# A change to a kernel

A Trainium2 kernel in Tile. Each change is traced through the code before it is run; then its result is given, and at the end why.

## The inputs

From the reference program:

~~~python
D_MODEL = 1024
BATCH = 1
SEQ = 256
DEPTH = 2
PLE_DIM = 256
HEAD_DIM = 64
DIFF_HEADS = 4
DIFF_QK = 2 * HEAD_DIM
DIFF_V = 2 * HEAD_DIM
FOX_HEADS = 4
FOX_DIM = HEAD_DIM
RET_HEADS = 4
RET_DIM = HEAD_DIM
WA = DIFF_HEADS * DIFF_V
WB = FOX_HEADS * FOX_DIM
WC = RET_HEADS * RET_DIM
MIX_WIDTH = WA + WB + WC
IN_SIZES = (DIFF_HEADS * DIFF_QK, DIFF_HEADS * DIFF_QK, WA, WB, WB, WB, FOX_HEADS, WC, WC, WC, WC)
IN_COLS = sum(IN_SIZES)
Q_BLOCK = 128
RET_CHUNK = 128
RET_THETA = 10000.0
D_FF_DENSE = 2816
N_EXPERTS = 8
TOP_K = 2
D_FF_EXPERT = 3584
N_DENSE = (DEPTH + 1) // 2
N_MOE = DEPTH // 2
EPS = 1e-6
NEG_INF = -1e30
kernel_name = "hymba_diff_fox_retnet_moe_trunk"
_drawn_inputs = setup_inputs
def setup_inputs(seed: int = 0) -> dict:
    key = jax.random.key(seed)
    ks = jax.random.split(key, 26)
    f32 = jnp.float32
    def nrm(k, shape, scale):
        return jax.random.normal(k, shape, f32) * scale
    def gain(k, shape):
        return 1.0 + 0.05 * jax.random.normal(k, shape, f32)
    return {
        "x": nrm(ks[0], (BATCH, SEQ, D_MODEL), 1.0),
        "p": nrm(ks[1], (DEPTH, BATCH, SEQ, PLE_DIM), 1.0),
        "norm_mix": gain(ks[2], (DEPTH, D_MODEL)),
        "w_in": nrm(ks[3], (DEPTH, D_MODEL, IN_COLS), D_MODEL ** -0.5),
        "b_forget": 3.0 + 0.5 * jax.random.normal(ks[4], (DEPTH, FOX_HEADS), f32),
        "lambda_q1": nrm(ks[5], (DEPTH, HEAD_DIM), 0.1),
        "lambda_k1": nrm(ks[6], (DEPTH, HEAD_DIM), 0.1),
        "lambda_q2": nrm(ks[7], (DEPTH, HEAD_DIM), 0.1),
        "lambda_k2": nrm(ks[8], (DEPTH, HEAD_DIM), 0.1),
        "diff_subln": gain(ks[9], (DEPTH, DIFF_V)),
        "ret_gn": gain(ks[10], (DEPTH, WC)),
        "w_out": nrm(ks[11], (DEPTH, MIX_WIDTH, D_MODEL), MIX_WIDTH ** -0.5),
        "norm_ffn": gain(ks[12], (DEPTH, D_MODEL)),
        "dense_w_gate": nrm(ks[13], (N_DENSE, D_MODEL, D_FF_DENSE), D_MODEL ** -0.5),
        "dense_w_up": nrm(ks[14], (N_DENSE, D_MODEL, D_FF_DENSE), D_MODEL ** -0.5),
        "dense_w_down": nrm(ks[15], (N_DENSE, D_FF_DENSE, D_MODEL), D_FF_DENSE ** -0.5),
        "router": nrm(ks[16], (N_MOE, D_MODEL, N_EXPERTS), D_MODEL ** -0.5),
        "moe_w_gate": nrm(ks[17], (N_MOE, N_EXPERTS, D_MODEL, D_FF_EXPERT), D_MODEL ** -0.5),
        "moe_w_up": nrm(ks[18], (N_MOE, N_EXPERTS, D_MODEL, D_FF_EXPERT), D_MODEL ** -0.5),
        "moe_w_down": nrm(ks[19], (N_MOE, N_EXPERTS, D_FF_EXPERT, D_MODEL), D_FF_EXPERT ** -0.5),
        "ple_norm": gain(ks[20], (DEPTH, D_MODEL)),
        "ple_gate": nrm(ks[21], (DEPTH, D_MODEL, D_MODEL), D_MODEL ** -0.5),
        "ple_proj": nrm(ks[22], (DEPTH, PLE_DIM, D_MODEL), PLE_DIM ** -0.5),
        "final_norm": gain(ks[23], (D_MODEL,)),
    }
def setup_inputs(seed=0):
    import zlib
    import numpy as np
    out = dict(_drawn_inputs(seed))
    spreads = {}
    factors = {'ple_norm': 4.411}
    for name, (base, spread) in spreads.items():
        noise = np.random.default_rng([zlib.crc32(name.encode()), seed]).standard_normal(out[name].shape)
        drawn = base * np.exp(spread * noise) if base else spread * noise
        out[name] = __import__('jax').numpy.asarray(drawn.astype(out[name].dtype))
    for name, factor in factors.items():
        out[name] = (out[name] * factor).astype(out[name].dtype)
    return out
~~~

## The kernel

This version passes the check below. Parts that the changes do not touch are left out, as marked.

~~~python
import math
from contextlib import ExitStack
import numpy as np
import concourse.bass as bass
import concourse.tile as tile
from concourse import mybir
from concourse.bass import ds
from concourse._compat import with_exitstack
FT = mybir.dt.float32
FR = mybir.dt.float32r
I32 = mybir.dt.int32
AF = mybir.ActivationFunctionType
OP = mybir.AluOpType
PSUM = bass.MemoryType.PSUM
D = 1024
S = 256
NT = 2
KD = D // 128
DEPTH = 2
PLE = 256
FD = 2816
FE = 3584
NE = 8
CAP = 128
EPS = 1e-6
NEG = -1e30
QA, KA, VA, QB, KB, VB, FB, QC, KC, VC, GC, END = 0, 512, 1024, 1536, 1792, 2048, 2304, 2308, 2564, 2820, 3076, 3332
_WIDTHS = [("ident", 128), ("mask", 384), ("tri", 128), ("cos", 256), ("sin", 256), ("decay", 4 * 256),
           ("slots", 128), ("below", 64), ("crow", 3), ("experts", 8)]
_AT = {}
# ... lines 31 to 34 left out
NCONST = _n
WMAX = 8 * 260
def _constants():
    c = np.zeros((128, NCONST), np.float32)
    def put(name, a):
        lo, hi = _AT[name]
        c[:, lo:hi] = np.asarray(a, np.float64).reshape(128, hi - lo)
# ... lines 42 to 76 left out
def hymba_trunk(ctx: ExitStack, tc: tile.TileContext, A: dict, out: bass.AP, stop=None, cap=CAP, dump=None):
    nc = tc.nc
    V, G, ACT, PE = nc.vector, nc.gpsimd, nc.scalar, nc.tensor
    pool = lambda name, bufs=1, **k: ctx.enter_context(tc.tile_pool(name=name, bufs=bufs, **k))
    scoped = lambda name, bufs=1, side="left": tc.tile_pool(name=name, bufs=bufs, side=side, reuse_waits="tile")
    cp = pool("consts")
    small = pool("small", 4)
    psum = pool("psum", 4, space=PSUM)
    gp = pool("gains", 1)
    def mmtile():
        return psum.tile([128, 512], FT, name="mm", tag="mm")
    def aux():
        return psum.tile([128, 512], FT, name="aux", tag="aux")
    h = cp.tile([128, NT, D], FT, name="h")
    ident = cp.tile([128, 128], FT, name="ident")
    mhalf = cp.tile([128, 8], FT, name="mhalf")
    G.memset(mhalf, -0.5)
    ones = cp.tile([128, 128], FT, name="ones")
    G.memset(ones, 1.0)
    C = {}
    def load(t, src):
        nc.sync.dma_start(t, src)
        return t
    def const(name, p):
        lo, hi = _AT[name]
        C[name] = load(p.tile([128, hi - lo], FT, name="c_" + name), A["consts"][:, lo:hi])
        return C[name]
    def bcast(row, n, p, name, **k):
        return load(p.tile([128, n], FT, name=name, **k),
                    bass.AP(tensor=row.tensor, offset=row.offset, ap=[[0, 128], [1, n]]))
    HALF = (slice(0, 512), slice(512, 1024))
    def load_x(t):
        for n in range(2):
            load(h[:, t, HALF[n]], A["x"][0, t * 128:(t + 1) * 128, HALF[n]])
    g_row = gp.tile([128, D], FT, name="gain")
    load(g_row[0:1], A["norm_mix"][0:1])
    load_x(0)
    load(ident, A["consts"][:, _AT["ident"][0]:_AT["ident"][1]])
    gain_0 = [aux() for n in range(2)]
    for n in range(2):
        PE.matmul(gain_0[n], ones[0:1], g_row[0:1, HALF[n]], start=True, stop=True)
    work = pool("work", 1)
    class Ring:
        def __init__(self, p, raw, parts):
            self.p, self.raw, self.parts = p, raw, parts
            self.more, self.n = None, 0
        def widen(self, p, raw):
            self.more, self.extra, self.n = p, raw, 0
        def fetch(self, src, nk, n, pieces=1):
            p, bufs = self.p, self.raw
            if self.more is not None:
                at, all_ = self.n % (self.raw + self.extra), self.raw + self.extra
                if (at + 1) * self.extra // all_ > at * self.extra // all_:
                    p, bufs = self.more, self.extra
                self.n += 1
            r = p.tile([128, WMAX], FT, name="raw", tag="raw", bufs=bufs)
            v = r[:, :nk * n].rearrange("p (k n) -> p k n", k=nk)
            w = src.rearrange("(k p) n -> p k n", p=128)
            for j in range(pieces):
                k = slice(j * nk // pieces, (j + 1) * nk // pieces)
                load(v[:, k], w[:, k])
            return v, nk, n
        def unit(self, src, nk=None, n=None):
            v, nk, n = self.fetch(src, nk, n) if not isinstance(src, tuple) else src
            m = nk // 2
            hs, ls = [], []
            for k in (slice(0, m), slice(m, nk)):
                hi, lo = (self.p.tile([128, WMAX // 2], FR, name=z, tag=z, bufs=self.parts)[:, :m * n]
                          .rearrange("p (k n) -> p k n", k=m) for z in ("whi", "wlo"))
                self.split = (ACT.copy(hi, v[:, k]),
                              V.tensor_tensor(lo, v[:, k], hi.bitcast(FT), op=OP.subtract))
                hs.append(hi)
                ls.append(lo)
            return hs, ls
    def mm(o, a, b, start, stop):
        return PE.matmul(o, a, b, start=start, stop=stop, skip_group_check=True)
    def steps(o, unit, ks, cut, x, r, x_first, start, stop):
        ks = list(ks)
        m = len(ks) // 2
        todo = []
        for z, (wh, wl) in enumerate(zip(*unit)):
            for w, xs in ((wh, x), (wl, x[:1])):
                for j in range(m):
                    for y in xs:
                        todo.append((cut(w, j), y[:, ks[z * m + j], r]))
        for n, (w, y) in enumerate(todo):
            a, b = (y, w) if x_first else (w, y)
            last = mm(o, a, b, start and n == 0, stop and n == len(todo) - 1)
        return last
    def tok_mm(o, x, ks, unit, n0, n, t, start, stop):
        r = slice(t * 128, (t + 1) * 128)
        return steps(o, unit, ks, lambda w, j: w[:, j, n0:n0 + n], x, r, True, start, stop)
    def col_mm(o, x, ks, unit, c0, start, stop):
        steps(o, unit, ks, lambda w, j: w[:, j, c0:c0 + 128], x, slice(0, S), False, start, stop)
    def split(hi, lo, src):
        ACT.copy(hi, src)
        V.tensor_tensor(lo, src, hi.bitcast(FT), op=OP.subtract)
    def rsqrt_mean(ss, n, scale=1.0):
        v = small.tile([128, 8], FT, name="rs_v")
        r = small.tile([128, 8], FT, name="rs_r")
        G.tensor_scalar(v[:, :n], ss, scale, EPS, op0=OP.mult, op1=OP.add)
        G.tensor_tensor(r[:, :n], v[:, :n], mhalf[:, :n], op=OP.pow)
        return r
    sums = {}
    def squares(t, n):
        if t not in sums:
            sums[t] = small.tile([128, 2], FT, name="rms_ss")
        sq = work.tile([128, 512], FT, name="sq")
        ACT.activation(sq, h[:, t, HALF[n]], AF.Square, accum_out=sums[t][:, n:n + 1])
    def add_h(t, n, a):
        V.tensor_tensor(h[:, t, HALF[n]], h[:, t, HALF[n]], a, op=OP.add)
        squares(t, n)
    def rms_scale(t):
        ss = sums.pop(t)
        tot = small.tile([128, 1], FT, name="rms_tot")
        G.tensor_tensor(tot, ss[:, 0:1], ss[:, 1:2], op=OP.add)
        return rsqrt_mean(tot, 1, 1.0 / D)
    def rms_rows(t, g, o, done=None):
        r = rms_scale(t)
        for n in range(2):
            gn = g[n] if isinstance(g, list) else g[:, HALF[n]]
            V.scalar_tensor_tensor(o[:, HALF[n]], h[:, t, HALF[n]], r[:, :1], gn, op0=OP.mult, op1=OP.mult)
            if done:
                done(n)
    def turn(src, x, t, k0=0, n=4):
        ps = aux()
        for j in range(n):
            PE.transpose(ps[:, j * 128:(j + 1) * 128], src[:, j * 128:(j + 1) * 128], ident)
        v = ps[:, :n * 128].rearrange("p (k n) -> p k n", k=n)
        r = slice(t * 128, (t + 1) * 128)
        split(x[0][:, k0:k0 + n, r], x[1][:, k0:k0 + n, r], v)
    def gain(row):
        return bcast(row, D, gp, "gain")
    def new_x(p):
        xh = p.tile([128, KD, S], FR, name="xh", tag="xh")
        xl = p.tile([128, KD, S], FR, name="xl", tag="xl")
        return xh, xl
    def norm_turned(p, xnp, g):
        x = new_x(p)
        for t in range(NT):
            xn = xnp.tile([128, D], FT, name="xn", tag="xn")
            rms_rows(t, g, xn, lambda n: turn(xn[:, HALF[n]], x, t, 4 * n))
        return x
    KS = (4, 6, 0, 2)
    def mixer(i, ring, xp, xnp, mp, wk, first=None):
# ... lines 222 to 225 left out
        K = {}
        def tok_chunks(*chunks):
# ... lines 228 to 237 left out
            for t in range(NT):
                for n, evict, us in work:
# ... lines 240 to 242 left out
                    evict(t, ps)
        def constants(c0):
            if c0 == QC:
                if i == 0:
                    const("tri", cp)
                K["crow"] = const("crow", mp)
                K["cos"], K["sin"] = const("cos", mp), const("sin", mp)
                K["mask"] = const("mask", mp)
                K["decay"] = const("decay", mp)
            elif c0 == VC:
                K["rgn"] = bcast(A["ret_gn"][i], 256, mp, "rgn")
                diff_lambda()
        def col_half(c0, o, half):
            u = ring.unit(win[:, c0 + half * 256:c0 + half * 256 + 256], 8, 256)
            for j in range(2):
                ps = mmtile()
                col_mm(ps[:, :S], x, range(8), u, j * 128, True, True)
                ACT.copy(o[:, 2 * half + j], ps[:, :S])
        otok = [xnp.tile([128, D], FT, name="xn", tag="xn") for t in range(NT)]
        def softmax_head(q, k, s, extra=None):
# ... lines 263 to 267 left out
            nz = wk.tile([128, 384], FT, name="nz")
            nm = small.tile([128, 2], FT, name="nm")
# ... lines 270 to 272 left out
            e = wk.tile([128, 384], FT, name="e", bufs=6)
# ... lines 274 to 277 left out
        def turn_w(w):
            ps = aux()
            for j in range(3):
                PE.transpose(ps[:, j * 128:(j + 1) * 128], w[:, j * 128:(j + 1) * 128], ident)
            wt = wk.tile([128, 384], FT, name="wt")
            ACT.copy(wt, ps[:, :384])
            return wt
        def av(o, wt, v, c0, n):
            c = slice(c0, c0 + n)
            mm(o[:, 0], wt[:, :128], v[:, 0, c], True, True)
            mm(o[:, 1], wt[:, 128:256], v[:, 0, c], True, False)
            mm(o[:, 1], wt[:, 256:], v[:, 1, c], False, True)
        va = mp.tile([128, NT, 512], FT, name="va")
        qa = mp.tile([128, 4, S], FT, name="qa")
        ka = mp.tile([128, 4, S], FT, name="ka")
        def diff_lambda():
            lq = mp.tile([128, 4, 64], FT, name="lq")
# ... lines 295 to 299 left out
            ls = small.tile([128, 2], FT, name="ls")
            le = small.tile([128, 2], FT, name="le")
            nlam = mp.tile([128, 1], FT, name="nlam")
            lj = wk.tile([128, 64], FT, name="lj", bufs=1)
# ... lines 304 to 309 left out
        def diff_scores(p):
            s = small.tile([128, 4], FT, name="ds")
# ... lines 312 to 323 left out
        def diff_out(p):
# ... lines 325 to 328 left out
            ss = small.tile([128, 2], FT, name="dss")
            for t in range(NT):
                sq = wk.tile([128, 128], FT, name="sq", bufs=1)
# ... lines 332 to 336 left out
        vb = mp.tile([128, NT, 256], FT, name="vb")
        fb = mp.tile([128, NT, 4], FT, name="fb")
        qkb = mp.tile([128, 4, S], FT, name="qkb")
        def vb_evict(t, ps):
            ACT.copy(vb[:, t], ps[:, :256])
            V.tensor_tensor(fb[:, t], ps[:, 256:260], bf, op=OP.add)
        def fox_rows():
            fz = small.tile([128, NT, 4], FT, name="fz", bufs=1)
            fe = small.tile([128, NT, 4], FT, name="fe", bufs=1)
# ... lines 346 to 351 left out
            sp = wk.tile([128, 2, NT, 4, 32], FT, name="rot_a", bufs=1)
# ... lines 353 to 357 left out
            for z in range(2):
# ... lines 359 to 364 left out
                rh = wk.tile([128, S], FR, name="row_h", bufs=1)
                row = mp.tile([128, S], FR, name=f"row{z}")
                ACT.copy(rh, ps[:, :S])
                rt = wk.tile([128, S], FT, name="row_t", bufs=1)
# ... lines 369 to 371 left out
        def fox_scores(hd):
            r = slice(64 * (hd % 2), 64 * (hd % 2) + 64)
            rr = slice(32 * hd, 32 * hd + 4)
            s = small.tile([128, 2], FT, name="fs", bufs=4)
            e = softmax_head(qkb[r, hd // 2], qkb[r, 2 + hd // 2], s, (K["row", 0][rr], K["row", 1][rr]))
            V.reciprocal(s, s)
            K["e", hd] = e, s
        def fox_out(hd):
            e, s = K.pop(("e", hd))
            wt = turn_w(e)
            ps = aux()
            o = ps[:, :128].rearrange("p (t n) -> p t n", t=NT)
            av(o, wt, vb, hd * 64, 64)
            for t in range(NT):
                V.tensor_scalar(otok[t][:, 512 + hd * 64:576 + hd * 64], o[:, t], s[:, t:t + 1], None, op0=OP.mult)
        qkc = mp.tile([128, 4, S], FT, name="qkc")
        vc = mp.tile([128, NT, 256], FT, name="vc")
        gc = mp.tile([128, NT, 256], FT, name="gc")
        oc = mp.tile([128, NT * 4, 64], FT, name="oc")
        def rotate(t, ps):
# ... lines 392 to 394 left out
            a = wk.tile([128, 2, 4, 64], FT, name="rot_a", bufs=1)
            b = wk.tile([128, 2, 4, 64], FT, name="rot_b", bufs=1)
# ... lines 397 to 408 left out
        def ret_scores(hd):
            dec = K["decay"].rearrange("p (h n) -> p h n", h=4)
            r = slice(64 * (hd % 2), 64 * (hd % 2) + 64)
            q, k = qkc[r, hd // 2], qkc[r, 2 + hd // 2]
            ps = aux()
            mm(ps[:, :256], k[:, :128], q, True, True)
            mm(ps[:, 256:384], k[:, 128:], q[:, 128:], True, True)
            at = wk.tile([128, 384], FT, name="at", bufs=4)
            V.tensor_tensor(at[:, :256], ps[:, :256], dec[:, hd], op=OP.mult)
            V.tensor_tensor(at[:, 256:], ps[:, 256:384], dec[:, hd, :128], op=OP.mult)
            K["at", hd] = at
        def ret_out():
# ... lines 421 to 425 left out
            mu = small.tile([128, 8], FT, name="mu", bufs=1)
# ... lines 427 to 429 left out
            sq = wk.tile([128, 2, 4, 64], FT, name="rot_b", bufs=1).rearrange("p w h d -> p (w h) d")
            ACT.activation(sq, oc, AF.Square)
            va8 = small.tile([128, 8], FT, name="va8", bufs=1)
# ... lines 433 to 438 left out
        def gc_evict(t, ps):
            ACT.activation(gc[:, t], ps[:, :256], AF.Silu)
# ... lines 441 to 470 left out
        tok_chunks((GC, 256, gc_evict))
        ox = new_x(xp)
        def turn_o(k):
            for t in range(NT):
                turn(otok[t][:, k * 128:(k + 2) * 128], ox, t, k, 2)
        turn_o(4)
        diff_out(2)
        turn_o(0)
        for t in range(NT):
            V.tensor_tensor(otok[t][:, 768:], oc[:, 4 * t:4 * t + 4].rearrange("p g n -> p (g n)"), gc[:, t],
                            op=OP.mult)
        turn_o(6)
# ... lines 483 to 485 left out
    def project_out(i, ring, ox, after=None, before=None):
        raws = [ring.fetch(A["w_out"][i][k * 128:(k + 2) * 128, :], 2, D) for k in KS]
        if before:
            before()
        y = [[mmtile() for n in range(2)] for t in range(NT)]
        for k, raw in zip(KS, raws):
            u = ring.unit(raw)
            for t in range(NT):
                for n in range(2):
                    tok_mm(y[t][n], ox, range(k, k + 2), u, n * 512, 512, t, k == KS[0], k == KS[-1])
                    if k == KS[-1]:
                        add_h(t, n, y[t][n])
                        if after:
                            after(t, n)
    def ple_turned(i, p):
        pt = p.tile([128, NT, 2 * PLE], FT, name="ptok", tag="xn")[:, :, :PLE]
        for t in range(NT):
            load(pt[:, t], A["p"][i, 0, t * 128:(t + 1) * 128, :])
        px = p.tile([128, 2, 2, S], FR, name="px", tag="xn")
        px = px[:, 0], px[:, 1]
        for t in range(NT):
            turn(pt[:, t], px, t, 0, 2)
        return px
    def ple_part(pp, px, u, t, n):
        ps = mmtile()
        last = tok_mm(ps, px, range(2), u, n * 512, 512, t, True, True)
        ACT.copy(pp[:, t, HALF[n]], ps)
        return last
    def ple_rows(pp, px, u):
        for t in range(NT):
            for n in range(2):
                ple_part(pp, px, u, t, n)
    def ple(i, ring, xp, xnp, pp, wk):
        g = gain(A["ple_norm"][i])
        x = norm_turned(xp, xnp, g)
        w = A["ple_gate"][i]
        for n in range(2):
            us = [ring.unit(w[kk * 512:(kk + 1) * 512, n * 512:(n + 1) * 512], 4, 512) for kk in range(2)]
            for t in range(NT):
                ps = mmtile()
                for kk in range(2):
                    tok_mm(ps, x, range(4 * kk, 4 * kk + 4), us[kk], 0, 512, t, kk == 0, kk == 1)
                c = slice(n * 512, (n + 1) * 512)
                sg = wk.tile([128, 512], FT, name="ple_sg")
                ACT.activation(sg, ps, AF.Sigmoid)
                V.tensor_tensor(sg, sg, pp[:, t, c], op=OP.mult)
                add_h(t, n, sg)
    def dense(ring, xp, xnp, fp, between):
        g = gain(A["norm_ffn"][0])
        x = norm_turned(xp, xnp, g)
        wg, wu, wd = A["dense_w_gate"][0], A["dense_w_up"][0], A["dense_w_down"][0]
        y = [[aux() for n in range(2)] for t in range(NT)]
        NF = FD // 256
        prev = None
        def down(f, hx):
            u = ring.unit(wd[f * 256:(f + 1) * 256, :], 2, D)
            for t in range(NT):
                for n in range(2):
                    tok_mm(y[t][n], hx, range(2), u, n * 512, 512, t, f == 0, f == NF - 1)
                    if f == NF - 1:
                        add_h(t, n, y[t][n])
        for f in range(NF):
            c = slice(f * 256, (f + 1) * 256)
            ps = [mmtile() for j in range(2)]
            us = [ring.unit(w[:, c], 8, 256) for w in (wg, wu)]
            hx = (fp.tile([128, 2, S], FR, name="hh"), fp.tile([128, 2, S], FR, name="hl"))
            if f == 0:
                for t in range(NT):
                    for z in range(2):
                        tok_mm(ps[t][:, z * 256:(z + 1) * 256], x, range(8), us[z], 0, 256, t, True, True)
            else:
                for z in range(2):
                    for j in range(2):
                        col_mm(ps[j][:, z * 256:(z + 1) * 256], x, range(8), us[z], j * 128, True, True)
            for j in range(2):
                sg = fp.tile([128, S], FT, name="sg")
                ACT.activation(sg, ps[j][:, :256], AF.Silu)
                V.tensor_tensor(sg, sg, ps[j][:, 256:], op=OP.mult)
                if f == 0:
                    turn(sg, hx, j, 0, 2)
                else:
                    split(hx[0][:, j], hx[1][:, j], sg)
            if f > 0:
                down(f - 1, prev)
            prev = hx
        down(NF - 1, prev)
        between()
    def routing(ep, logits, g, below, fill):
        below = below.rearrange("p (e j) -> p e j", e=NE)
        xrow = ep.tile([128, NT, D], FT, name="xrow", bufs=1)
        lg = ep.tile([128, NT, NE], FT, name="lg", bufs=1)
        rank = ep.tile([128, NT, NE], FT, name="rank", bufs=1)
        sel = ep.tile([128, NT, NE], FT, name="sel", bufs=1)
        gate = ep.tile([128, NT, NE], FT, name="gate", bufs=1)
        slot = ep.tile([128, NT, NE], FT, name="slot", bufs=1)
        s1 = ep.tile([128, 4], FT, name="s1", bufs=1)
        rs = ep.tile([128, NT], FT, name="rs", bufs=1)
        def row(t, n):
            V.tensor_tensor(xrow[:, t, HALF[n]], h[:, t, HALF[n]], g[:, HALF[n]], op=OP.mult)
        for t in range(NT):
            l = lg[:, t]
            V.tensor_copy(l, logits[t][:, :NE])
            G.tensor_copy(rs[:, t:t + 1], rms_scale(t)[:, :1])
            cmp = ep.tile([128, 2, NE, NE], FT, name="cmp", bufs=2)
            lj = l[:, None, :].to_broadcast([128, NE, NE])
            li = l[:, :, None].to_broadcast([128, NE, NE])
            V.tensor_tensor(cmp[:, 0], lj, li, op=OP.is_gt)
            V.tensor_tensor(cmp[:, 1], lj, li, op=OP.is_equal)
            V.tensor_tensor(cmp[:, 1], cmp[:, 1], below, op=OP.mult)
            V.tensor_tensor(cmp[:, 0], cmp[:, 0], cmp[:, 1], op=OP.add)
            V.tensor_reduce(rank[:, t], cmp[:, 0], axis=mybir.AxisListType.X, op=OP.add)
            V.tensor_scalar(sel[:, t], rank[:, t], 2.0, None, op0=OP.is_lt)
            if t == 0:
                row(0, 0)
                row(0, 1)
                row(1, 0)
        row(1, 1)
        fill()
        ps = aux()
        tri = C["tri"]
        mm(ps[:, :NE], tri, sel[:, 0], True, True)
        mm(ps[:, NE:2 * NE], ones, sel[:, 0], True, False)
        mm(ps[:, NE:2 * NE], tri, sel[:, 1], False, True)
        mm(ps[:, 2 * NE:3 * NE], ones, sel[:, 0], True, False)
        mm(ps[:, 2 * NE:3 * NE], ones, sel[:, 1], False, True)
        for t in range(NT):
            V.tensor_tensor(slot[:, t], sel[:, t], ps[:, t * NE:(t + 1) * NE], op=OP.mult)
        V.tensor_scalar(slot, slot, -1.0, None, op0=OP.add)
        def gates():
            for t in range(NT):
                V.tensor_scalar(lg[:, t], lg[:, t], rs[:, t:t + 1], None, op0=OP.mult)
                V.tensor_reduce(s1[:, t:t + 1], lg[:, t], axis=mybir.AxisListType.X, op=OP.max, negate=True)
                ex = ep.tile([128, NE], FT, name="ex", bufs=2)
                ACT.activation(ex, lg[:, t], AF.Exp, bias=s1[:, t:t + 1])
                V.scalar_tensor_tensor(ex, ex, 1.0, sel[:, t], op0=OP.mult, op1=OP.mult,
                                       accum_out=s1[:, 2 + t:3 + t])
                V.reciprocal(s1[:, 2 + t:3 + t], s1[:, 2 + t:3 + t])
                V.tensor_scalar(gate[:, t], ex, s1[:, 2 + t:3 + t], None, op0=OP.mult)
        cmax = ep.tile([128, 1], FT, name="cmax", bufs=1)
        cmax_i = ep.tile([1, 1], I32, name="cmax_i", bufs=1)
        V.tensor_reduce(cmax, ps[:, 2 * NE:3 * NE], axis=mybir.AxisListType.X, op=OP.max)
        V.tensor_copy(cmax_i, cmax[0:1])
        return xrow, slot, gate, rs, cmax_i, gates
    def moe(ring, ep, slots, experts, routed, ready):
        xrow, slot, gate, rs, cmax_i, gates = routed
        wg, wu, wd = A["moe_w_gate"][0], A["moe_w_up"][0], A["moe_w_down"][0]
        NF = FE // 512
        def rows(w, e, r0, n, c):
            if isinstance(e, int):
                return w[e, r0:r0 + n, c]
            return w[ds(e, 1), r0:r0 + n, c].rearrange("o r c -> (o r) c")
        todo = []
        def step():
            if todo:
                todo.pop(0)()
        class Job:
            def __init__(self, e, col, n, gcol, last=False):
                self.e, self.col, self.n, self.gcol, self.last = e, col, n, gcol, last
                self.y = None
            def prepare(self):
                pe = ep.tile([128, NT, 128], FT, name="pe")
                self.xg = (ep.tile([128, KD, 128], FR, name="xgh"), ep.tile([128, KD, 128], FR, name="xgl"))
                self.pt = ep.tile([128, NT, 128], FR, name="pt")
                self.rs = ep.tile([128, 1], FT, name="rs_slot")
                def choose():
                    for t in range(NT):
                        if self.n < 128:
                            V.memset(pe[:, t, self.n:], 0.0)
                        V.tensor_scalar(pe[:, t, :self.n], slots[:, :self.n], self.col(t), None, op0=OP.is_equal)
                def gather(k0):
                    ps = aux()
                    for j in range(4):
                        k = k0 + j
                        for t in range(NT):
                            mm(ps[:, j * 128:(j + 1) * 128], xrow[:, t, k * 128:(k + 1) * 128], pe[:, t],
                               t == 0, t == NT - 1)
                    split(self.xg[0][:, k0:k0 + 4], self.xg[1][:, k0:k0 + 4], ps.rearrange("p (k n) -> p k n", k=4))
                def back():
                    ps = aux()
                    for t in range(NT):
                        PE.transpose(ps[:, t * 128:(t + 1) * 128], pe[:, t], ident)
                    for t in range(NT):
                        mm(ps[:, 256:257], pe[:, t], rs[:, t:t + 1], t == 0, t == NT - 1)
                    ACT.copy(self.pt, ps[:, :256].rearrange("p (t n) -> p t n", t=NT))
                    ACT.copy(self.rs, ps[:, 256:257])
                return [choose, lambda: gather(0), lambda: gather(4), back]
            def project(self, w, f):
                ps = mmtile()
                for kk in range(2):
                    u = (ready.pop(0) if ready else
                         ring.unit(rows(w, self.e, kk * 512, 512, slice(f * 512, (f + 1) * 512)), 4, 512))
                    tok_mm(ps, self.xg, range(4 * kk, 4 * kk + 4), u, 0, 512, 0, kk == 0, kk == 1)
                    step()
                return ps
            def down_units(self, f):
                return [ring.unit(rows(wd, self.e, f * 512 + kk * 256, 256, slice(0, D)), 2, D) for kk in range(2)]
            def down(self, f, hx, us):
                if f == 0:
                    self.y = [aux() for n in range(2)]
                for kk, n in ((0, 0), (0, 1), (1, 0), (1, 1)) if f < NF - 1 else ((0, 0), (1, 0), (0, 1), (1, 1)):
                    tok_mm(self.y[n], (hx[0][:, 2 * kk:2 * kk + 2], hx[1][:, 2 * kk:2 * kk + 2]), range(2), us[kk],
                           n * 512, 512, 0, f == 0 and kk == 0, f == NF - 1 and kk == 1)
                if f == NF - 1:
                    self.scatter()
            def scatter(self):
                yx = (ep.tile([128, D], FR, name="yxh", tag="yxh", bufs=1),
                      ep.tile([128, D], FR, name="yxl", tag="yxl", bufs=1))
                for n in range(2):
                    split(yx[0][:, HALF[n]], yx[1][:, HALF[n]], self.y[n])
                def add(t, n):
                    ps = aux()
                    for z in range(2):
                        mm(ps, self.pt[:, t], yx[z][:, HALF[n]], z == 0, z == 1)
                    V.scalar_tensor_tensor(h[:, t, HALF[n]], ps, self.gcol(t), h[:, t, HALF[n]], op0=OP.mult,
                                           op1=OP.add)
                    if self.last:
                        squares(t, n)
                for t in range(NT):
                    for n in range(2):
                        todo.append(lambda t=t, n=n: add(t, n))
        def run(jobs, between=None):
            steps = jobs[0].prepare()
            for s in steps[:3]:
                s()
            todo.append(steps[3])
            if between:
                between()
            cuts = [(n, f) for n in range(len(jobs)) for f in range(NF)]
            back = None
            for cut in cuts + [None]:
                if cut:
                    job, f = jobs[cut[0]], cut[1]
                    ps = job.project(wg, f)
                if back:
                    pt = aux()
                    for j in range(4):
                        PE.transpose(pt[:, j * 128:(j + 1) * 128], back[2][:, j * 128:(j + 1) * 128], ident)
                if cut:
                    pu = job.project(wu, f)
                    sg = ep.tile([128, 512], FT, name="sg")
                    with tc.issue_after(ring.split[0].ins):
                        ACT.activation(sg, ps, AF.Silu, scale=job.rs)
                if back:
                    hx = (ep.tile([128, 4, 128], FR, name="hxh"), ep.tile([128, 4, 128], FR, name="hxl"))
                    with tc.issue_after(ring.split[0].ins), tc.issue_after(ring.split[1].ins):
                        split(hx[0], hx[1], pt.rearrange("p (k n) -> p k n", k=4))
                    us = back[0].down_units(back[1])
                if cut:
                    with tc.issue_after(ring.split[1].ins):
                        V.scalar_tensor_tensor(sg, pu, job.rs, sg, op0=OP.mult, op1=OP.mult)
                if back:
                    back[0].down(back[1], hx, us)
                if cut:
                    back = (job, f, sg)
                    if f == NF - 3 and cut[0] + 1 < len(jobs):
                        todo.extend(jobs[cut[0] + 1].prepare())
            while todo:
                step()
        ei = ep.tile([128, 1], FT, name="ei", bufs=1)
        hot = ep.tile([128, NE], FT, name="hot", bufs=1)
        se = ep.tile([128, NT, 2], FT, name="se", bufs=1)
        def overflow():
            V.memset(ei, 0.0)
            n_max = nc.values_load(cmax_i[0:1, 0:1], min_val=0, max_val=S)
            with tc.If(n_max > cap):
                with tc.For_i(0, NE, 1) as e:
                    V.tensor_scalar(hot, experts, ei, None, op0=OP.is_equal)
                    V.tensor_scalar(ei, ei, 1.0, None, op0=OP.add)
                    for t in range(NT):
                        for z, src in ((0, slot), (1, gate)):
                            hj = ep.tile([128, NE], FT, name="hj", bufs=2)
                            V.scalar_tensor_tensor(hj, hot, 1.0, src[:, t], op0=OP.mult, op1=OP.mult,
                                                   accum_out=se[:, t, z:z + 1])
                    for s0 in range(cap, S, 128):
                        sc = ep.tile([128, NT], FT, name="sc", bufs=2)
                        V.tensor_scalar(sc, se[:, :, 0], float(-s0), None, op0=OP.add)
                        run([Job(e, lambda t: sc[:, t:t + 1], min(128, S - s0), lambda t: se[:, t, 1:2])])
                for t in range(NT):
                    for n in range(2):
                        squares(t, n)
        run([Job(e, lambda t, e=e: slot[:, t, e:e + 1], cap, lambda t, e=e: gate[:, t, e:e + 1], e == NE - 1)
             for e in range(NE)], lambda: todo.append(gates))
        overflow()
    def store():
        for t in range(NT):
            nc.sync.dma_start(out[0, t * 128:(t + 1) * 128, :], h[:, t])
    ring = Ring(pool("ring"), 4, 6)
    stack = ctx.enter_context(ExitStack())
    load_x(1)
    first = ring.fetch(A["w_in"][0][:, VB:VB + 260], 8, 260, 2)
    for t in range(NT):
        for n in range(2):
            squares(t, n)
    def scaled_router():
        g = gain(A["norm_ffn"][1])
        rt = load(cp.tile([128, KD, NE], FT, name="router"), A["router"][0].rearrange("(k p) e -> p k e", p=128))
        gc = load(small.tile([128, KD], FT, name="gcol", bufs=1), A["norm_ffn"][1].rearrange("(k p) -> p k", p=128))
        V.tensor_tensor(rt, rt, gc[:, :, None].to_broadcast([128, KD, NE]), op=OP.mult)
        return g, rt
    with scoped("xt", 2, "right") as xp, scoped("xn", 2, "right") as xnp:
        with scoped("mix0") as mp, scoped("mixw0", 2) as wk:
            ox = mixer(0, ring, xp, xnp, mp, wk, first)
            project_out(0, ring, ox)
        if stop == "mix0":
            return store()
        with scoped("ffn", 2) as fp, scoped("ple0") as pl:
            pp = pl.tile([128, NT, D], FT, name="pp")
            dense(ring, xp, xnp, fp, lambda: ple_rows(pp, ple_turned(0, xnp), ring.unit(A["ple_proj"][0], 2, D)))
            if stop == "ffn0":
                return store()
            ple(0, ring, xp, xnp, pp, fp)
            if stop == "ple0":
                return store()
        with scoped("mix1") as mp, scoped("mixw1", 2) as wk:
            ox = mixer(1, ring, xp, xnp, mp, wk)
            hT = g1 = rg = None
            def prepare_route():
                nonlocal hT, g1, rg
                hT = xp.tile([128, KD, S], FT, name="hT", tag="xh")
                g1, rg = scaled_router()
            logits = [None, None]
            def turn_h(t, n):
                ps = aux()
                for j in range(4):
                    k = 4 * n + j
                    PE.transpose(ps[:, j * 128:(j + 1) * 128], h[:, t, k * 128:(k + 1) * 128], ident)
                r = slice(t * 128, (t + 1) * 128)
                return ACT.copy(hT[:, 4 * n:4 * n + 4, r], ps.rearrange("p (k n) -> p k n", k=4))
            def score(t, n):
                if n == 0:
                    logits[t] = aux()
                for k in range(4 * n, 4 * n + 4):
                    mm(logits[t][:, :NE], hT[:, k, t * 128:(t + 1) * 128], rg[:, k], k == 0, k == KD - 1)
            def after(t, n):
                if (t, n) != (1, 1):
                    turn_h(t, n)
                if (t, n) == (1, 0):
                    score(0, 0)
                    score(0, 1)
# ... lines 825 to 829 left out
        ring.widen(rp, 6)
        slots, below, experts = [const(n, pl) for n in ("slots", "below", "experts")]
        pp = pl.tile([128, NT, D], FT, name="pp")
        with tc.high_priority(60):
            px = ple_turned(1, xnp)
        unit = ring.unit(A["ple_proj"][1], 2, D)
        first = ring.unit(A["moe_w_gate"][0, 0, :512, :512], 4, 512)
        with tc.issue_after(ple_part(pp, px, unit, 0, 0).ins):
            turned = turn_h(1, 1)
            score(1, 0)
            score(1, 1)
        def fill():
            ple_part(pp, px, unit, 0, 1)
            ple_part(pp, px, unit, 1, 0)
            ple_part(pp, px, unit, 1, 1)
        routed = routing(pl, logits, g1, below, fill)
    with scoped("moe", 2, "right") as ep:
        moe(ring, ep, slots, experts, routed, [first])
    if stop == "moe":
        return store()
    with scoped("xt1", 1, "right") as xp, scoped("xn1", 2, "right") as xnp:
        ple(1, ring, xp, xnp, pp, xnp)
        g = gain(A["final_norm"])
        for t in range(NT):
            o = xnp.tile([128, D], FT, name="xn", tag="xn")
            rms_rows(t, g, o, lambda n: nc.sync.dma_start(out[0, t * 128:(t + 1) * 128, HALF[n]], o[:, HALF[n]]))
    stack.close()
_INS = ['x', 'p', 'norm_mix', 'w_in', 'b_forget', 'lambda_q1', 'lambda_k1', 'lambda_q2', 'lambda_k2', 'diff_subln',
        'ret_gn', 'w_out', 'norm_ffn', 'dense_w_gate', 'dense_w_up', 'dense_w_down', 'router', 'moe_w_gate',
        'moe_w_up', 'moe_w_down', 'ple_norm', 'ple_gate', 'ple_proj', 'final_norm']
_OUTS = [((1, S, D), 'float32')]
def kernel(**inputs):
    import concourse.bacc as _bacc
    from concourse.bass_utils import run_bass_kernel_spmd as _run
    nc = _bacc.Bacc("TRN2", target_bir_lowering=False, num_devices=1)
    arrays, aps = {}, {}
    for name in _INS + ["consts"]:
        a = _constants() if name == "consts" else np.ascontiguousarray(inputs[name])
        arrays[f"in_{name}_dram"] = a
        aps[name] = nc.dram_tensor(f"in_{name}_dram", a.shape, mybir.dt.from_np(a.dtype), kind="ExternalInput").ap()
    shape, dtype = _OUTS[0]
    o = nc.dram_tensor("out_0_dram", shape, mybir.dt.from_np(np.dtype(dtype)), kind="ExternalOutput").ap()
# ... lines 872 to 876 left out
~~~

## The check

Each version is built for the chip and then run in the instruction-level simulator with its race detector on. The run must end, and the outputs must be finite and agree with the reference within bounds. A version can fail by a data race, a semaphore race, a deadlock, NaN or inf, wrong values, a read of memory that it has not written, or a refusal by the build. The simulator fills memory that was never written with NaN and refuses most reads of bytes that still belong to an earlier tile. Tile gives a tile its slot at its first write; tiles of one tag take their slots in the order in which the code first writes them, while other ready work may be reordered; a deadlock over slots is found when the kernel is built.

## Change 1, to the kernel above

~~~diff
--- before.py
+++ after.py
@@ -122,9 +122,11 @@
             self.more, self.n = None, 0
         def widen(self, p, raw):
             self.more, self.extra, self.n = p, raw, 0
-        def fetch(self, src, nk, n, pieces=1):
+        def fetch(self, src, nk, n, pieces=1, extra=False):
             p, bufs = self.p, self.raw
-            if self.more is not None:
+            if extra:
+                p, bufs = self.more, self.extra
+            elif self.more is not None:
                 at, all_ = self.n % (self.raw + self.extra), self.raw + self.extra
                 if (at + 1) * self.extra // all_ > at * self.extra // all_:
                     p, bufs = self.more, self.extra
@@ -136,15 +138,22 @@
                 k = slice(j * nk // pieces, (j + 1) * nk // pieces)
                 load(v[:, k], w[:, k])
             return v, nk, n
-        def unit(self, src, nk=None, n=None):
+        def unit(self, src, nk=None, n=None, scale=None):
             v, nk, n = self.fetch(src, nk, n) if not isinstance(src, tuple) else src
             m = nk // 2
             hs, ls = [], []
             for k in (slice(0, m), slice(m, nk)):
                 hi, lo = (self.p.tile([128, WMAX // 2], FR, name=z, tag=z, bufs=self.parts)[:, :m * n]
                           .rearrange("p (k n) -> p k n", k=m) for z in ("whi", "wlo"))
-                self.split = (ACT.copy(hi, v[:, k]),
-                              V.tensor_tensor(lo, v[:, k], hi.bitcast(FT), op=OP.subtract))
+                if scale is None:
+                    self.split = (ACT.copy(hi, v[:, k]),
+                                  V.tensor_tensor(lo, v[:, k], hi.bitcast(FT), op=OP.subtract))
+                else:
+                    for j in range(m):
+                        f = scale[:, k.start + j:k.start + j + 1]
+                        ACT.activation(hi[:, j], v[:, k.start + j], AF.Copy, scale=f)
+                        V.scalar_tensor_tensor(lo[:, j], v[:, k.start + j], f, hi[:, j].bitcast(FT), op0=OP.mult,
+                                               op1=OP.subtract)
                 hs.append(hi)
                 ls.append(lo)
             return hs, ls
@@ -178,19 +187,20 @@
         G.tensor_tensor(r[:, :n], v[:, :n], mhalf[:, :n], op=OP.pow)
         return r
     sums = {}
-    def squares(t, n):
-        if t not in sums:
-            sums[t] = small.tile([128, 2], FT, name="rms_ss")
+    def squares(t, c):
+        ss = small.tile([128, 1], FT, name="rms_ss", bufs=8)
         sq = work.tile([128, 512], FT, name="sq")
-        ACT.activation(sq, h[:, t, HALF[n]], AF.Square, accum_out=sums[t][:, n:n + 1])
-    def add_h(t, n, a):
-        V.tensor_tensor(h[:, t, HALF[n]], h[:, t, HALF[n]], a, op=OP.add)
-        squares(t, n)
+        ACT.activation(sq[:, :c.stop - c.start], h[:, t, c], AF.Square, accum_out=ss)
+        if t in sums:
+            tot = small.tile([128, 1], FT, name="rms_tot")
+            G.tensor_tensor(tot, sums[t], ss, op=OP.add)
+            ss = tot
+        sums[t] = ss
+    def add_h(t, c, a):
+        V.tensor_tensor(h[:, t, c], h[:, t, c], a, op=OP.add)
+        squares(t, c)
     def rms_scale(t):
-        ss = sums.pop(t)
-        tot = small.tile([128, 1], FT, name="rms_tot")
-        G.tensor_tensor(tot, ss[:, 0:1], ss[:, 1:2], op=OP.add)
-        return rsqrt_mean(tot, 1, 1.0 / D)
+        return rsqrt_mean(sums.pop(t), 1, 1.0 / D)
     def rms_rows(t, g, o, done=None):
         r = rms_scale(t)
         for n in range(2):
@@ -494,7 +504,7 @@
                 for n in range(2):
                     tok_mm(y[t][n], ox, range(k, k + 2), u, n * 512, 512, t, k == KS[0], k == KS[-1])
                     if k == KS[-1]:
-                        add_h(t, n, y[t][n])
+                        add_h(t, HALF[n], y[t][n])
                         if after:
                             after(t, n)
     def ple_turned(i, p):
@@ -515,21 +525,38 @@
         for t in range(NT):
             for n in range(2):
                 ple_part(pp, px, u, t, n)
-    def ple(i, ring, xp, xnp, pp, wk):
-        g = gain(A["ple_norm"][i])
-        x = norm_turned(xp, xnp, g)
+    def ple_gate(i, ring, extra=False):
+        g = load(small.tile([128, KD], FT, name="gcol", bufs=2), A["ple_norm"][i].rearrange("(k p) -> p k", p=128))
         w = A["ple_gate"][i]
+        raws = [[ring.fetch(w[kk * 512:(kk + 1) * 512, n * 512:(n + 1) * 512], 4, 512, extra=extra)
+                 for kk in range(2)] for n in range(2)]
+        return lambda n, kk: ring.unit(raws[n][kk], scale=g[:, 4 * kk:4 * kk + 4])
+    def ple(xp, pp, wk, gate, done=None):
+        x = new_x(xp)
+        r = []
+        us = []
+        for t in range(NT):
+            for n in range(2):
+                turn(h[:, t, HALF[n]], x, t, 4 * n)
+                if t == 0:
+                    us.append(gate(0, n))
+            r.append(rms_scale(t))
         for n in range(2):
-            us = [ring.unit(w[kk * 512:(kk + 1) * 512, n * 512:(n + 1) * 512], 4, 512) for kk in range(2)]
+            if n > 0:
+                us = [gate(n, kk) for kk in range(2)]
             for t in range(NT):
-                ps = mmtile()
-                for kk in range(2):
-                    tok_mm(ps, x, range(4 * kk, 4 * kk + 4), us[kk], 0, 512, t, kk == 0, kk == 1)
-                c = slice(n * 512, (n + 1) * 512)
-                sg = wk.tile([128, 512], FT, name="ple_sg")
-                ACT.activation(sg, ps, AF.Sigmoid)
-                V.tensor_tensor(sg, sg, pp[:, t, c], op=OP.mult)
-                add_h(t, n, sg)
+                w = 256 if done and n == t == 1 else 512
+                for c0 in range(n * 512, (n + 1) * 512, w):
+                    c = slice(c0, c0 + w)
+                    ps = mmtile()[:, :w]
+                    for kk in range(2):
+                        tok_mm(ps, x, range(4 * kk, 4 * kk + 4), us[kk], c0 - n * 512, w, t, kk == 0, kk == 1)
+                    sg = wk.tile([128, 512], FT, name="ple_sg")[:, :w]
+                    ACT.activation(sg, ps, AF.Sigmoid, scale=r[t][:, :1])
+                    V.tensor_tensor(sg, sg, pp[:, t, c], op=OP.mult)
+                    add_h(t, c, sg)
+                if done:
+                    done(t, n)
     def dense(ring, xp, xnp, fp, between):
         g = gain(A["norm_ffn"][0])
         x = norm_turned(xp, xnp, g)
@@ -543,7 +570,7 @@
                 for n in range(2):
                     tok_mm(y[t][n], hx, range(2), u, n * 512, 512, t, f == 0, f == NF - 1)
                     if f == NF - 1:
-                        add_h(t, n, y[t][n])
+                        add_h(t, HALF[n], y[t][n])
         for f in range(NF):
             c = slice(f * 256, (f + 1) * 256)
             ps = [mmtile() for j in range(2)]
@@ -626,7 +653,7 @@
         V.tensor_reduce(cmax, ps[:, 2 * NE:3 * NE], axis=mybir.AxisListType.X, op=OP.max)
         V.tensor_copy(cmax_i, cmax[0:1])
         return xrow, slot, gate, rs, cmax_i, gates
-    def moe(ring, ep, slots, experts, routed, ready):
+    def moe(ring, ep, slots, experts, routed, ready, before_overflow):
         xrow, slot, gate, rs, cmax_i, gates = routed
         wg, wu, wd = A["moe_w_gate"][0], A["moe_w_up"][0], A["moe_w_down"][0]
         NF = FE // 512
@@ -699,7 +726,7 @@
                     V.scalar_tensor_tensor(h[:, t, HALF[n]], ps, self.gcol(t), h[:, t, HALF[n]], op0=OP.mult,
                                            op1=OP.add)
                     if self.last:
-                        squares(t, n)
+                        squares(t, HALF[n])
                 for t in range(NT):
                     for n in range(2):
                         todo.append(lambda t=t, n=n: add(t, n))
@@ -745,6 +772,7 @@
         hot = ep.tile([128, NE], FT, name="hot", bufs=1)
         se = ep.tile([128, NT, 2], FT, name="se", bufs=1)
         def overflow():
+            ring.more = None
             V.memset(ei, 0.0)
             n_max = nc.values_load(cmax_i[0:1, 0:1], min_val=0, max_val=S)
             with tc.If(n_max > cap):
@@ -761,10 +789,14 @@
                         V.tensor_scalar(sc, se[:, :, 0], float(-s0), None, op0=OP.add)
                         run([Job(e, lambda t: sc[:, t:t + 1], min(128, S - s0), lambda t: se[:, t, 1:2])])
                 for t in range(NT):
+                    ss = sums.pop(t)
                     for n in range(2):
-                        squares(t, n)
+                        squares(t, HALF[n])
+                    G.tensor_copy(ss, sums[t])
+                    sums[t] = ss
         run([Job(e, lambda t, e=e: slot[:, t, e:e + 1], cap, lambda t, e=e: gate[:, t, e:e + 1], e == NE - 1)
              for e in range(NE)], lambda: todo.append(gates))
+        before_overflow()
         overflow()
     def store():
         for t in range(NT):
@@ -775,11 +807,11 @@
     first = ring.fetch(A["w_in"][0][:, VB:VB + 260], 8, 260, 2)
     for t in range(NT):
         for n in range(2):
-            squares(t, n)
+            squares(t, HALF[n])
     def scaled_router():
         g = gain(A["norm_ffn"][1])
         rt = load(cp.tile([128, KD, NE], FT, name="router"), A["router"][0].rearrange("(k p) e -> p k e", p=128))
-        gc = load(small.tile([128, KD], FT, name="gcol", bufs=1), A["norm_ffn"][1].rearrange("(k p) -> p k", p=128))
+        gc = load(small.tile([128, KD], FT, name="gcol", bufs=2), A["norm_ffn"][1].rearrange("(k p) -> p k", p=128))
         V.tensor_tensor(rt, rt, gc[:, :, None].to_broadcast([128, KD, NE]), op=OP.mult)
         return g, rt
     with scoped("xt", 2, "right") as xp, scoped("xn", 2, "right") as xnp:
@@ -791,9 +823,10 @@
         with scoped("ffn", 2) as fp, scoped("ple0") as pl:
             pp = pl.tile([128, NT, D], FT, name="pp")
             dense(ring, xp, xnp, fp, lambda: ple_rows(pp, ple_turned(0, xnp), ring.unit(A["ple_proj"][0], 2, D)))
+            gate = ple_gate(0, ring)
             if stop == "ffn0":
                 return store()
-            ple(0, ring, xp, xnp, pp, fp)
+            ple(xp, pp, fp, gate)
             if stop == "ple0":
                 return store()
         with scoped("mix1") as mp, scoped("mixw1", 2) as wk:
@@ -843,16 +876,25 @@
             ple_part(pp, px, unit, 1, 0)
             ple_part(pp, px, unit, 1, 1)
         routed = routing(pl, logits, g1, below, fill)
+    gates = []
     with scoped("moe", 2, "right") as ep:
-        moe(ring, ep, slots, experts, routed, [first])
+        moe(ring, ep, slots, experts, routed, [first], lambda: gates.append(ple_gate(1, ring, True)))
     if stop == "moe":
         return store()
     with scoped("xt1", 1, "right") as xp, scoped("xn1", 2, "right") as xnp:
-        ple(1, ring, xp, xnp, pp, xnp)
         g = gain(A["final_norm"])
-        for t in range(NT):
-            o = xnp.tile([128, D], FT, name="xn", tag="xn")
-            rms_rows(t, g, o, lambda n: nc.sync.dma_start(out[0, t * 128:(t + 1) * 128, HALF[n]], o[:, HALF[n]]))
+        o = [xnp.tile([128, D], FT, name="xn", tag="xn") for t in range(NT)]
+        def finish(t, n):
+            if n == 0:
+                V.tensor_tensor(o[t][:, HALF[0]], h[:, t, HALF[0]], g[:, HALF[0]], op=OP.mult)
+                return
+            r = rms_scale(t)
+            ACT.activation(o[t][:, HALF[0]], o[t][:, HALF[0]], AF.Copy, scale=r[:, :1])
+            V.scalar_tensor_tensor(o[t][:, HALF[1]], h[:, t, HALF[1]], r[:, :1], g[:, HALF[1]], op0=OP.mult,
+                                   op1=OP.mult)
+            for z in range(2):
+                nc.sync.dma_start(out[0, t * 128:(t + 1) * 128, HALF[z]], o[t][:, HALF[z]])
+        ple(xp, pp, xnp, gates[0], finish)
     stack.close()
 _INS = ['x', 'p', 'norm_mix', 'w_in', 'b_forget', 'lambda_q1', 'lambda_k1', 'lambda_q2', 'lambda_k2', 'diff_subln',
         'ret_gn', 'w_out', 'norm_ffn', 'dense_w_gate', 'dense_w_up', 'dense_w_down', 'router', 'moe_w_gate',
~~~

### Trace

**Step 1. The hunks, in order.**
- `Ring.fetch`: new `extra` flag that picks `self.more` with `self.extra` slots, tag "raw".
- `Ring.unit`: new `scale`; per k slice, an `AF.Copy` with a [128,1] scale into `whi`, and a `scalar_tensor_tensor` into `wlo`. `self.split` is not set on that path.
- `squares`, `add_h`: take a slice; one [128,1] `rms_ss` (8 slots) per piece, pieces summed into `rms_tot` (4 slots).
- `project_out`, `dense`, `scatter`, first squares: pass `HALF[n]`.
- `ple_gate`: loads `gcol` (2 slots) and four raw tiles. `ple` turns raw `h`, puts the gain in the weights and the rms factor in the Sigmoid scale.
- `moe`: `before_overflow`; `overflow` sets `ring.more = None` and copies the new sums into the old tile.
- Tail: `o` tiles, `finish`, and a 256-wide split of the last piece.

**Step 2. Algebra of the gate.** The old code computed sum over d of (h·r·g)·w, then Sigmoid. The new code computes Sigmoid(r · sum h·(g·w)), with r per token. Tokens lie on the output partitions of `ps`, because `tok_mm` passes x first, and `r[t][:, :1]` is per partition too. The weight row index is k·128+p, which is what `"(k p) -> p k"` gives `gcol`. The slice `g[:, 4*kk:4*kk+4]` matches rows kk·512 onward. In `unit`, m=2 and `k.start + j` runs 0,1 then 2,3, inside four columns. The algebra agrees.

**Step 3. Precision.** `hi` is v·f rounded to FR, and `lo` is v·f − hi in fp32. `steps` still forms wh·xh, wh·xl and wl·xh. Raw `h` is split by the same `split`, and relative error does not depend on the missing factor r. The Trainium skill's ScalarE page puts the affine in fp32 with one rounding, so the residual holds to fp32 level.

**Step 4. Operand rules of the new instructions.** The ACTIVATE scale may be a [128,1] pointer by the ScalarE page of the Trainium skill, and the skill's page on the ScalarE activation tables lists Copy among the functions with their own operand handling, without forbidding a pointer scale. `hi[:, j]` is [128,512], as is `v[:, k.start + j]`. The vector op has SBUF inputs `v`, `hi` and `f`, all starting at partition 0. `sg` and `ps` are full-height too. No GpSimd operand is in PSUM: `rms_ss` and `rms_tot` are in `small`.

**Step 5. Raw slots, layer 0.** `ple_gate(0, ring)` follows `ring.unit(A["ple_proj"][0], ...)`, so `more` is None and four tiles take the four slots. Does anything fetch before they are consumed? `ple` fetches nothing; `gate(n, kk)` receives tuples. Each slot frees at its splits, before the layer 1 mixer fetches.

**Step 6. Part slots.** `gate(0,0)` and `gate(0,1)` write 2+2 of 6 `whi` (and `wlo`). `gate(1,0)` takes the other two; `gate(1,1)` needs the slots of `gate(0,0)`, whose last readers are the n=0, t=1 matmuls. Those are coded earlier and wait for `x`, `us` and an `mm` slot, whose earlier readers are coded earlier too. No cycle forms.

**Step 7. Raw slots, layer 1.** `before_overflow()` runs before `ring.more = None`, so `self.more` is the six-slot pool; four of six are held. Overflow then fetches only from `self.p`, with four slots, each unit consuming its raw at once. The held tiles cannot block the loop. Is that pool open at the last `ple`? Its creation is in left-out lines 825 to 829, but `moe` used it after the "xt" block closed, and the only printed later close is `stack.close()`, after `ple`.

**Step 8. Loads outstanding across the If.** The four loads and `gcol` are issued before `tc.If`, and their readers come after it. Tile emits the waits for those readers, and no instruction inside writes these slots. `gcol` slots go ple 0, router, ple 1; the third reuses the first, whose readers ended in layer 0.

**Step 9. Sums.** For t=0 in `project_out`: piece 0 makes `ss`; piece 1 makes `ss` and a total. `sums` holds one total per t, two of four slots. Before MoE, `routing` calls `rms_scale` for both, so the last expert starts afresh. Is the last expert's total lost when overflow runs? `ss = sums.pop(t)` saves tile A; two squares make total C; `G.tensor_copy(ss, sums[t])` writes A only on the taken path. `sums[t] = ss` leaves A in both cases. Totals A, B, C, D fill exactly four slots. The next, E in the final `ple`, needs A's slot, and A's last reader `rms_scale(0)` comes before any `add_h`. `rms_ss` has eight slots and each lives only until its add.

**Step 10. `rs_r` slots.** In the final `ple`, `r[0]` and `r[1]` stay live to the end; `finish(0,1)` takes a third and `finish(1,1)` a fourth. Four slots suffice. In layer 0 only two are live.

**Step 11. Order on `h`.** All four `turn` calls read `h` before the first `add_h` writes it, and Tile tracks that write after read. `finish(t,0)` reads half 0 after `add_h(t, HALF[0])`; later pieces write only half 1. At n=1 the total for t holds both halves: for t=1, 512+256+256 columns. `rms_scale` then pops it, giving the mean over 1024.

**Step 12. The 256-wide pieces.** With n=t=1, c0 is 512 and 768, so n0 is 0 and 256, inside the 512 columns of the unit. Each piece has its own `mmtile()` bank with its own start. `sq[:, :256]` suits the `h` slice.

**Step 13. Output.** `o[0]` and `o[1]` take the two "xn" slots at `finish(0,0)` and `finish(1,0)`. No `xn` tile is used by the new `ple`, so no third claimant exists. Half 0 is h·g then ·r in place; half 1 is the fused form; both are stored afterward. The "gain" slot's earlier reader `row` is finished with before this load.

**Step 14. `ring.split`.** The scaled path leaves it stale. Its readers are in `run`, where each follows an unscaled `unit` through `project` or `down_units`, apart from the one ready unit, which was unscaled too.

**Step 15. Space.** Growth is four small `rms_ss` slots and one `gcol` slot, a few hundred bytes at most; the full total cannot be formed.

**Step 16. Weighing.** No fault was found. The riskiest new access is the read of the four prefetched raw tiles and of A after the conditional block; `p, bufs = self.more, self.extra` with `ring.more = None`, and `G.tensor_copy(ss, sums[t])`, close it. What remains is a builder refusal of `AF.Copy` with a pointer scale, or a slot problem at the If. The forecast is a pass.

Verdict before the run: it passes the check (chance of passing: 86 in 100).

### Result

The version passed the check.

## Why change 1 passed

A near version deadlocked:

~~~text
DeadlockException: Deadlock detected!
Tile whi_14068 (needed by I-14011, BassTileConditionalBlock from kernel.py::773) is waiting for a slot of tag 'whi' (without tag= or offset=, a tile's tag is its name) of pool 'ring' (bufs=6); only 2 of that tag's slots are held (by whi_13984, whi_13990), but this control-flow block can't start until as many are free as its body uses.
If the tiles on a line above must be live at the same time, raise bufs= for their tag or give some of them another tag.
  line 909, in kernel: with tile.TileContext(nc) as tc:
~~~

From that version to this one (the hunks that bear on the fault; 3 others are left out):

~~~diff
--- before.py
+++ after.py
@@ -532,13 +532,17 @@
                  for kk in range(2)] for n in range(2)]
         return lambda n, kk: ring.unit(raws[n][kk], scale=g[:, 4 * kk:4 * kk + 4])
-    def ple(xp, pp, wk, gate, ready, done=None):
+    def ple(xp, pp, wk, gate, done=None):
         x = new_x(xp)
         r = []
+        us = []
         for t in range(NT):
             for n in range(2):
                 turn(h[:, t, HALF[n]], x, t, 4 * n)
+                if t == 0:
+                    us.append(gate(0, n))
             r.append(rms_scale(t))
         for n in range(2):
-            us = [ready.pop(0) if ready else gate(n, kk) for kk in range(2)]
+            if n > 0:
+                us = [gate(n, kk) for kk in range(2)]
             for t in range(NT):
                 w = 256 if done and n == t == 1 else 512
@@ -769,4 +773,5 @@
         se = ep.tile([128, NT, 2], FT, name="se", bufs=1)
         def overflow():
+            ring.more = None
             V.memset(ei, 0.0)
             n_max = nc.values_load(cmax_i[0:1, 0:1], min_val=0, max_val=S)
@@ -869,10 +877,7 @@
             ple_part(pp, px, unit, 1, 1)
         routed = routing(pl, logits, g1, below, fill)
-    units = []
-    def ahead():
-        ring.gate = ple_gate(1, ring, True)
-        units.append(ring.gate(0, 0))
+    gates = []
     with scoped("moe", 2, "right") as ep:
-        moe(ring, ep, slots, experts, routed, [first], ahead)
+        moe(ring, ep, slots, experts, routed, [first], lambda: gates.append(ple_gate(1, ring, True)))
     if stop == "moe":
         return store()
~~~

The fragile place is the conditional block in `overflow()`. The near version's message states the rule: the block "can't start until as many are free as its body uses". There `ahead()` ran `ring.gate(0, 0)` before the block. One scaled `unit` writes two `whi` tiles, and their last readers are the matmuls of `ple`, after the block. So two of six `whi` slots were held while the body, which calls `unit` repeatedly through `run`, needs more than the four left, as the refusal shows.

This version runs only `gates.append(ple_gate(1, ring, True))` before the block. That loads `gcol` and four raw tiles and splits nothing; `us.append(gate(0, n))` splits inside `ple`. No `whi` or `wlo` slot is held at entry.

The four raw tiles are held across the block too, in the widened pool of six slots. `ring.more = None` sends the body's fetches to `self.p`, whose four raw slots have no such holder. Without that line the body would draw on the pool with four of six slots held, and would likely meet the same refusal (not run).

Totals fit as well: two `rms_tot` are held and the body makes two, of four.

On a chip. No chip run of this version is shown, and a pass in the simulator leaves that open.

The trace in hindsight. The forecast was right. Steps 7 and 9 come closest to the deciding place: raw tiles and totals held across the block. The block's entry rule is absent, and step 6 counts `whi` only inside `ple`, so the risk that the near version met was not closed explicitly.

Step 9 is false in "needs A's slot": the slots of C and D are free after their last read, `G.tensor_copy(ss, sums[t])`, so E can take one. Step 10 is false in "stay live to the end": `r[0]` is last read by the Sigmoid at n=1, t=0, before `finish(0, 1)` makes the third tile.

Step 7 rested partly on the left-out creation of the widened pool. The pass settles the build doubts of step 16: the pointer scale on `AF.Copy` and the slots at the If.

To carry over. When work is prefetched ahead of a Tile conditional block and consumed after it, count for each tag the slots held across the block by tiles that its body does not use, plus those its body uses (at most `bufs`), against `bufs`, including tags that a helper such as `unit` writes.
